# A change to a kernel

A Trainium2 kernel in raw Bass. Each change is traced through the code before it is run; then its result is given, and at the end why.

## The inputs

From the reference program:

~~~python
D_MODEL = 1024
BATCH = 1
SEQ = 512
DEPTH = 1
DEC_BATCH = 8
DEC_SEQ = 4
PAST_LEN = 4096
PAGE_SIZE = 128
GLA_HEADS = 4
GLA_DV = D_MODEL // (2 * GLA_HEADS)
GLA_DK = GLA_DV // 2
GLA_RANK = 16
GLA_TAU = 16.0
GLA_CHUNK = 64
GLA_WIDTH = GLA_HEADS * GLA_DV
NSA_HEADS = 8
NSA_KV_HEADS = 2
NSA_GROUP = NSA_HEADS // NSA_KV_HEADS
NSA_HEAD_DIM = D_MODEL // (2 * NSA_HEADS)
NSA_WIDTH = NSA_HEADS * NSA_HEAD_DIM
CMP_BLK = 32
CMP_STRIDE = 16
CMP_HIDDEN = 2 * NSA_HEAD_DIM
SLC_BLK = 64
SLC_TOP_N = 16
WINDOW = 512
NSA_QBLK = 64
FORCE_BONUS = 1e4
NEG = -1e30
MIX_WIDTH = GLA_WIDTH + NSA_WIDTH
D_FF = -(-8 * D_MODEL // (3 * 256)) * 256
ALPHA = (2 * DEPTH) ** 0.25
BETA = (8 * DEPTH) ** -0.25
KV_W = 2 * NSA_KV_HEADS * NSA_HEAD_DIM
IN_SIZES = (GLA_HEADS * GLA_DK, GLA_HEADS * GLA_DK, GLA_WIDTH, GLA_RANK, GLA_WIDTH,
            NSA_WIDTH, KV_W, KV_W, KV_W, 3 * NSA_HEADS)
IN_WIDTH = sum(IN_SIZES)
IN_SPLITS = tuple(int(v) for v in np.cumsum(IN_SIZES)[:-1])
~~~

The reference program's inputs, by name, type and shape:

~~~text
x_prompt: float32 [1, 512, 1024]
x_sample: float32 [8, 4, 1024]
state_gla: float32 [1, 8, 4, 64, 128]
cache_cmp_kv: float32 [1, 320, 128, 2, 2, 64]
cache_slc_kv: float32 [1, 320, 128, 2, 2, 64]
cache_win_kv: float32 [1, 8, 512, 2, 2, 64]
page_table: int32 [8, 32]
c_prompt: float32 [1, 1024]
c_sample: float32 [8, 1024]
ln_in_g: float32 [1024]
ln_in_b: float32 [1024]
w_ada: float32 [1, 1024, 6144]
b_ada: float32 [1, 6144]
w_in: float32 [1, 1024, 2856]
gla_w_a2: float32 [1, 16, 256]
gla_b_a: float32 [1, 256]
gla_norm_g: float32 [1, 128]
cmp_pe: float32 [1, 32, 2, 64]
cmp_w1: float32 [1, 2, 2048, 128]
cmp_b1: float32 [1, 2, 128]
cmp_w2: float32 [1, 2, 128, 64]
w_o: float32 [1, 1024, 1024]
ln1_g: float32 [1, 1024]
ln1_b: float32 [1, 1024]
w_ffn_in: float32 [1, 1024, 5632]
w_ffn_out: float32 [1, 2816, 1024]
ln2_g: float32 [1, 1024]
ln2_b: float32 [1, 1024]
~~~

## The kernel

This version passes the check below. Parts that the changes do not touch are left out, as marked.

~~~python
from contextlib import ExitStack
import concourse.bass as bass
from concourse import mybir
ALU = mybir.AluOpType
ACT = mybir.ActivationFunctionType
F32 = mybir.dt.float32
I32 = mybir.dt.int32
U32 = mybir.dt.uint32
AX = mybir.AxisListType
P = 128
D = 1024
KD = D // P
# ... lines 13 to 16 left out
NT = LP + LS
HALF = NT // 2
# ... lines 19 to 22 left out
GH, DK, DV = 4, 64, 128
RANK, TAU = 16, 16.0
CH = 32
NCH = LP // CH
NH, G, R, HD = 8, 2, 4, 64
ROWS = G * R * DS
# ... lines 29 to 42 left out
NQ = 32
NG = P // NQ
GELU_A, GELU_C = 0.7978845608028654, 0.044715
ZQG, ZKG, ZVG, ZRG, ZQN, ZKV = 0, 2, 4, 8, 12, 16
# ... lines 47 to 59 left out
S_IN = N_ADA1
# ... lines 61 to 65 left out
def build(nc, a, out):
    (y_t, gla_p, gla_s, cmp_p, cmp_s, slc_p, slc_s, win_p, win_s) = out
    gate_scr = nc.dram_tensor("gate_scr", (LS, R, G, 3), F32, kind="Internal").ap()
    with ExitStack() as ctx:
# ... lines 70 to 72 left out
        def sem(name):
            if name not in sems:
                sems[name] = ctx.enter_context(nc.semaphore(name))
            return sems[name]
        RX = sb("trunk", [P, KD * NT])
        RM = sb("mixreg", [P, KD * NT])
# ... lines 79 to 81 left out
        RC = sb("creg", [P, SPAN * KVW])
        RS = sb("sreg", [P, SPAN * KVW + 4 * KVW])
        X = RX[:, :].rearrange("p (k t) -> p k t", k=KD)
        XC = RM[:, :].rearrange("p (k t) -> p k t", k=KD)
        MIXT = XC
        U = RC[:, 0:KD * NT].rearrange("p (k t) -> p k t", k=KD)
        xsum = RC[:, 0:NT]
        SQ = RS[:, 0:KD * NT].rearrange("p (k t) -> p k t", k=KD)
        Z = RZ[:, :].rearrange("p (k t) -> p k t", k=ZT)
        HT = Z
# ... lines 92 to 95 left out
        ones = sb("ones", [P, P])
# ... lines 97 to 102 left out
        lnv = sb("lnv", [P, 6, KD])
# ... lines 104 to 129 left out
        same = sb("same", [P, QG, ROWS])
# ... lines 131 to 139 left out
        PS = ctx.enter_context(nc.psum_tensor("PS", [P, 8, 512], F32))
# ... lines 141 to 143 left out
        QW = NT // NG
        rows4 = rstd[:, 0:QW]
# ... lines 146 to 198 left out
        SBV = SBF.rearrange("p (t c x) -> p t c x", t=SPAN, c=2)
        WBF = RS[:, SPAN * KVW:SPAN * KVW + 4 * KVW]
        WBV = WBF.rearrange("p (t c x) -> p t c x", t=4, c=2)
# ... lines 202 to 228 left out
        IB = [[RS[:, 4864 + (4 * s + n) * HALF:4864 + (4 * s + n + 1) * HALF] for n in range(4)] for s in range(2)]
        def pair_banks(n):
            return [2 + 3 * (n % 2) + m for m in range(3)]
        FB = [[RS[:, (9 * s + n) * HALF:(9 * s + n + 1) * HALF] for n in range(5)] for s in range(2)]
# ... lines 233 to 240 left out
        KH = KF // 2
        LH, WH = KH * HALF, KH * P
        o2_order = (0, 2, 3, 1)
        def o2_in(n, m):
            j = o2_order.index(m)
            return (sem(f"ring_full{(S_F2 + j) % RING}"), 16 * ((S_F2 + 4 * (n // 2) + j) // RING + 1)) if n % 2 == 0 else (sem(f"x_in{j}"), 16 * (n // 2 + 2))
        wpair = [[ring[(S_F2 + o2_order.index(m)) % RING][:, 0:WH] for m in range(4)], [RC[:, 1024 + m * WH:1024 + (m + 1) * WH] for m in range(4)]]
        wpairk = [[w.rearrange("p (k c) -> p k c", c=P) for w in q] for q in wpair]
        S2 = [RS[:, m * WH:(m + 1) * WH] for m in range(4)]
        S2k = [x.rearrange("p (k c) -> p k c", c=P) for x in S2]
        HB = [[HT[:, a * KH:(a + 1) * KH, b * HALF:(b + 1) * HALF] for b in range(2)] for a in range(2)]
        T2 = [x.rearrange("p (k t) -> p k t", k=KH) for x in (RS[:, 22 * HALF:22 * HALF + LH], RM[:, 0:LH])]
        T2 = T2 + [HB[0][1], W1[:, :, :, :, :].rearrange("p a b j x -> p (a b j x)")[:, 0:LH].rearrange("p (k t) -> p k t", k=KH)]
        o2p1 = [RC[:, 6656 + n * HALF:6656 + (n + 1) * HALF] for n in range(2)]
        o2u2, o2u3, o2t12 = (RC[:, 6656 + n * HALF:6656 + (n + 1) * HALF] for n in range(2, 5))
        o2t22, o2t21 = (RM[:, LH + n * HALF:LH + (n + 1) * HALF] for n in range(2))
# ... lines 257 to 263 stand in the diff
        def block_differences(dst, b11, b12, b21, b22):
            return ((dst[0], b12, b11, ALU.subtract), (dst[1], b22, dst[0], ALU.subtract), (dst[2], b22, b12, ALU.subtract),
                    (dst[3], b21, dst[1], ALU.subtract))
        def taps(c):
            return [PS[:, 2 + c, n * XW:(n + 1) * XW].rearrange("p (g n) -> p g n", g=G) for n in range(2)]
        def middle(c):
            return PS[:, 5, c * XW:(c + 1) * XW].rearrange("p (g n) -> p g n", g=G)
        def matmul(o, lhsT, rhs, start, stop, **kw):
            return nc.tensor.matmul(o, lhsT, rhs, start=start, stop=stop, **kw)
        block = ctx.enter_context(nc.Block())
        @block.sync
        def _(sp):
            for n in range(4):
                sp.dma_start(X[:, 2 * n:2 * n + 2, :], a["x_t"][:, 2 * n:2 * n + 2, :]).then_inc(sem(f"x_in{n}"), 16)
            def stretch(src, base, count, views):
                full = count // RING
                with sp.Fori(0, full) as i:
                    for k in range(RING):
                        sp.wait_ge(sem("weights_used"), i * (2 * RING) + 2 * (base + k - RING + 1))
                        s = (base + k) % RING
                        sp.dma_start(views[s], src[bass.ds(i * RING + k, 1)].rearrange("o p x -> p (o x)")
                                     ).then_inc(sem(f"ring_full{s}"), 16)
                for n in range(base + full * RING, base + count):
                    sp.wait_ge(sem("weights_used"), 2 * (n - RING + 1))
                    sp.dma_start(views[n % RING], src[n - base]).then_inc(sem(f"ring_full{n % RING}"), 16)
            for n in range(RING):
                sp.dma_start(ring[n], a["w_ada"][n]).then_inc(sem(f"ring_full{n}"), 16)
            for n in range(RING, N_ADA1):
                sp.wait_ge(sem("weights_used"), 2 * (n - RING + 1))
                sp.dma_start(ring[n % RING], a["w_ada"][n]).then_inc(sem(f"ring_full{n % RING}"), 16)
            def turn_loads(i, slots):
                for k in slots:
                    for src, n in ((a["w_in"], S_IN + 2 * k), (a["w_ada"][N_ADA1:], S_IN + 2 * k + 1)):
                        sp.wait_ge(sem("weights_used"), i * 16 + 2 * (n - RING + 1))
                        sp.dma_start(ring[n % RING], src[bass.ds(i * RING + k, 1)].rearrange("o p x -> p (o x)")
# ... lines 299 to 303 left out
            sp.wait_ge(sem("weights_used"), 2 * (n - RING + 1))
            sp.dma_start(ring[n % RING][:, 0:KD * MISC], a["w_misc"]).then_inc(sem(f"ring_full{n % RING}"), 16)
            sp.wait_ge(sem("weights_used"), 2 * (n - RING + 2))
            sp.dma_start(ring[(n + 1) % RING], a["w_ada"][N_ADA1 + N_IN - 1]).then_inc(sem(f"ring_full{(n + 1) % RING}"), 16)
            sp.wait_ge(sem("weights_used"), 2 * S_O)
# ... lines 309 to 347 left out
            stretch(a["w_o"], S_O, N_O, ring)
            stretch(a["w_ada"][N_ADA1 + N_IN:], S_ADA3, N_ADA3, ring)
            stretch(a["w_f1"], S_F1, N_F1, ring)
            for n in range(N_F2):
                if n < RING:
                    sp.wait_ge(sem("weights_used"), 2 * (S_F2 + n - RING + 1))
                elif n % RING == 0:
# ... lines 355 to 364 stand in the diff
            nset = [0]
            def fill(t, v):
                nset[0] += 1
                nc.gpsimd.memset(t, v).then_inc(sem("pool_set"), 1)
                pool.wait_ge(sem("pool_set"), nset[0])
            fill(ident[:, :], 0.0)
            nc.gpsimd.affine_select(out=ident[:, :], in_=ident[:, :], compare_op=ALU.not_equal, fill=1.0, base=0, pattern=[[-1, P]],
                                    channel_multiplier=1).then_inc(sem("ident_ready"), 1)
            fill(ones[:, :], 1.0 / D)
            small = ((lnv, a["lnv"]), (bada, a["b_ada"]), (pe_t, a["pe"]), (cb1, a["b1"]), (w2, a["w2"]),
                     (wa2, a["wa2"]), (ba, a["ba"]), (gng, a["gng"]))
            for dst, src in small:
                pool.dma_start(dst[:], src).then_inc(sem("consts_in"), 16)
# ... lines 378 to 420 left out
            xs = X[:, :, LP:NT].rearrange("p (a k) (b q) -> p a k b q", a=2, q=DS)
            ms = mod[:, :, :, 1:NC].rearrange("p c (a k) b -> p c a k b", a=2)
            shp = [P, QT, DB, DS]
            def sample_u(nth, chunk, n):
                for a_ in range(2):
                    pool.wait_ge(sem("ln_h"), nth * KD + QT * (a_ + 1))
# ... lines 427 to 429 left out
            pool.wait_ge(sem("ln_var"), 1)
            w = wslot[S_IN % RING].rearrange("p (a k) (h c) -> p a h k c", a=2, h=2)
            pool.wait_ge(sem(f"ring_full{S_IN % RING}"), 16 * (S_IN // RING + 1))
            for n, (o, x, y, op) in enumerate(block_sums([SWI[:, 0, m] for m in range(4)], w[:, 0, 0], w[:, 1, 0], w[:, 0, 1], w[:, 1, 1])):
# ... lines 434 to 452 left out
            for lo in range(2):
                rows = slice(lo * DK, (lo + 1) * DK)
                for hp in range(2):
                    o = 3 * GW + (2 * hp + lo) * DB * LS
                    diag = RC[rows, o:o + DB * (LS + DS)].rearrange("p (b t) -> p b t", b=DB)[:, :, 0:DS]
                    nc.gpsimd.tensor_copy(diag, E[2][rows, hp, LP:NT].rearrange("p (b q) -> p b q", b=DB)).then_inc(sem("gla_vm"), 1)
# ... lines 459 to 514 left out
            nc.gpsimd.tensor_tensor(T2[0], HB[0][1], HB[0][0], ALU.subtract).then_inc(sem("u_s"), 1)
        @block.tensor
        def _(pe):
            def sum_mean(nth):
                pe.wait_ge(sem("x_sum"), (KD + 1) if nth == 1 else 3 * KD + 2)
                for h in range(2):
                    last = matmul(stat[0][:, h, :], ones[:, :], xsum[:, h * HALF:(h + 1) * HALF], True, True)
                last.then_inc(sem("ln_mean"), 1)
            def ln_mean():
# ... lines 524 to 528 left out
                last.then_inc(sem("ln_mean"), 1)
            def ln_var(nth):
                for k in range(KD):
                    pe.wait_ge(sem("ln_sq"), nth * KD + k + 1)
                    for q in range(NG):
                        last = matmul(PS[q * NQ:(q + 1) * NQ, 2, 0:QW], ones[:, 0:NQ], SQ[:, k, q * QW:(q + 1) * QW], k == 0, k == KD - 1)
                last.then_inc(sem("ln_var"), 1)
            def ln_spread(nth):
                pe.wait_ge(sem("ln_rstd"), nth + 1)
                for q in range(NG):
                    last = matmul(PS[:, q, 0:QW], ones[q * NQ:q * NQ + 1, :], rows4[q * NQ:q * NQ + 1, :], True, True)
                last.then_inc(sem("ln_bc"), 1)
# ... lines 541 to 551 left out
                last.then_inc(sem("weights_used"), 2)
# ... lines 553 to 590 left out
            def in_pair(n):
                a, b, c = pair_banks(n)
                slot = S_IN + 2 * n
# ... lines 594 to 596 left out
                def p2():
                    if n == 0:
                        pe.wait_ge(sem("ln_u"), KD // 2)
                        pe.wait_ge(sem("mod_one"), 3 + KD // 2)
                    pe.wait_ge(sem("blk_copy"), 2 * n + 1)
                    product(a, lambda q: w[:, QT + q, 0:P], lambda q: U[:, QT + q, 0:HALF], False).then_inc(sem("blk_prod"), 1)
# ... lines 603 to 608 left out
                last.then_inc(sem("blk_prod"), 1)
# ... lines 610 to 617 left out
                product(b, lambda q: sw[:, 1, q, :], lambda q: TW[:, 1, q, :], True).then_inc(sem("blk_prod"), 1)
# ... lines 619 to 622 left out
                product(c, lambda q: sw[:, 0, q, :], lambda q: TW[:, 0, q, :], True).then_inc(sem("blk_prod"), 1)
# ... lines 624 to 629 left out
                product(b, lambda q: sw[:, 2, q, :], lambda q: TW[:, 2, q, :], False).then_inc(sem("blk_prod"), 1)
                pe.wait_ge(sem("blk_copy"), 2 * n + 2)
                if n == 0:
                    pe.wait_ge(sem("u_s"), 8)
                product(c, lambda q: sw[:, 3, q, :], lambda q: U[:, QT + q, HALF:NT], False).then_inc(sem("blk_prod"), 1)
                pe.wait_ge(sem("blk_sum"), 5 * n + ISUM["u3"])
                product(b, lambda q: w[:, QT + q, P:2 * P], lambda q: TW[:, 3, q, :], False).then_inc(sem("weights_used"), 2)
            for n in range(N_IN):
# ... lines 638 to 643 left out
                    project(lambda c: wm[:, c, :], 1, U, MISC).then_inc(sem("weights_used"), 2)
                    row_turn(N_ADA1 + n - 1)
                slot = S_IN + 2 * n + 1
# ... lines 647 to 650 left out
                last.then_inc(sem("weights_used"), 2)
# ... lines 652 to 669 left out
            src = [ZVG + i for i in range(4)] + [ZKV + i for i in range(6)]
            for t in range(TT + 1):
# ... lines 672 to 679 left out
                bank = 4 - 4 * (t % 2)
# ... lines 681 to 735 left out
            def prompt_rows(h):
                hp, lo = h // 2, (h % 2) * DK
                for t in range(TT):
                    bank, o = rows_of(h, t)
                    matmul(PS[:, bank, o:o + P], ATT[:, h, t, :], VT[:, t, h * DV:(h + 1) * DV], t % 2 == 0, False, skip_group_check=True)
                for t in range(TT):
                    bank, o = rows_of(h, t)
# ... lines 743 to 839 left out
            def values(t):
# ... lines 841 to 844 left out
                for k in range(j + 1):
                    for q, c in ((0, 768 + P), (1, 1024 + P)):
                        rows = slice((g ^ q) * HD, (g ^ q) * HD + HD)
# ... lines 848 to 903 left out
            def batch(b, waited, more):
# ... lines 905 to 933 left out
                for n in range(9):
# ... lines 935 to 943 left out
                    for t in range(4):
                        src = SBV[:, 4 * n - 4 + t, 0, :] if n else WBV[:, t, 0, :]
# ... lines 946 to 985 left out
            for k in range(N_O):
                slot_ready(S_O, 0, k)
                for f in range(2):
# ... lines 989 to 994 left out
                    last.then_inc(sem("weights_used"), 1)
            pe.wait_ge(sem("x_res"), KD)
            sum_mean(1)
            first = N_ADA1 + N_IN
            for k in range(5):
# ... lines 1000 to 1002 left out
                if k == 1:
                    ln_var(1)
# ... lines 1005 to 1007 left out
                if k == 2:
                    ln_spread(1)
            def product(bank, w, src, start):
                for c in range(QT):
                    last = matmul(PS[:, bank, 0:HALF], w(c), src(c), start and c == 0, c == QT - 1, skip_group_check=not start)
                return last
            def ffn_in(i, slots):
                for k in slots:
# ... lines 1016 to 1020 left out
                    def p1():
# ... lines 1022 to 1026 left out
                        last.then_inc(sem("blk_prod"), 1)
                    def p2():
                        if head:
                            pe.wait_ge(sem("ln_u"), KD // 2 + KD)
                        pe.wait_ge(sem("blk_copy"), 2 * NPAIR + i * 2 * RING + 2 * k + 1)
                        product(a, lambda q: w[:, QT + q, 0, :], lambda q: U[:, QT + q, 0:HALF], False).then_inc(sem("blk_prod"), 1)
                    p1()
                    if head:
                        p2()
# ... lines 1036 to 1040 left out
                    product(b, lambda q: sw[:, 1, q, :], lambda q: TW[:, 1, q, :], True).then_inc(sem("blk_prod"), 1)
                    pe.wait_ge(sem("blk_sum"), ff_sums(i, k, "g2"))
                    product(c, lambda q: sw[:, 0, q, :], lambda q: TW[:, 0, q, :], True).then_inc(sem("blk_prod"), 1)
                    if not head:
                        p2()
                    pe.wait_ge(sem("blk_sum"), ff_sums(i, k + 2, "u2"))
                    if head:
                        pe.wait_ge(sem("blk_s"), 4 * NPAIR + 4)
                    product(b, lambda q: sw[:, 2, q, :], lambda q: TW[:, 2, q, :], False).then_inc(sem("blk_prod"), 1)
                    pe.wait_ge(sem("blk_copy"), 2 * NPAIR + i * 2 * RING + 2 * k + 2)
                    product(c, lambda q: sw[:, 3, q, :], lambda q: U[:, QT + q, HALF:NT], False).then_inc(sem("blk_prod"), 1)
                    pe.wait_ge(sem("blk_sum"), ff_sums(i, k + 2, "u3"))
                    product(b, lambda q: w[:, QT + q, 1, :], lambda q: TW[:, 3, q, :], False).then_inc(sem("weights_used"), 2)
            full = N_F1 // RING
            ffn_in(0, range(RING))
# ... lines 1056 to 1065 stand in the diff
                def slot(m):
                    pe.wait_ge(*o2_in(n, m))
                def s3():
                    pe.wait_ge(sem("blk_s"), BW2 + 4 if n == 0 else BW2 + 3 + 4 * (n + 1))
                    long_product(d, S2k[3], HB[1][1], True).then_inc(sem("blk_prod"), 1)
                if n == 0:
                    pe.wait_ge(sem("h_ready"), N_F1 - 1)
                elif n == 1:
                    pe.wait_ge(sem("h_ready"), N_F1)
                else:
                    pe.wait_ge(sem("blk_sum"), BS2 + 6 * (n - 1))
                slot(0)
# ... lines 1078 to 1086 stand in the diff
                else:
                    pe.wait_ge(sem("blk_s"), BW2 + 3 + 4 * (n + 1))
                long_product(b, S2k[1], T2[1], True).then_inc(sem("blk_prod"), 1)
                if n == 0:
                    pe.wait_ge(sem("u_s"), 17)
                long_product(c, S2k[0], T2[0], True).then_inc(sem("blk_prod"), 1)
                pe.wait_ge(sem("blk_sum"), BS2 + 6 * n + 1)
                if n == 0:
                    pe.wait_ge(sem("blk_s"), BW2 + 6)
# ... lines 1096 to 1112 stand in the diff
            def link(ins):
                step[0] += 1
                ins.then_inc(sem("act_step"), 1)
                act.wait_ge(sem("act_step"), step[0])
            def ln_act(nth):
                for k in range(KD):
                    act.wait_ge(sem("ln_cent"), nth * KD + k + 1)
                    nc.scalar.activation(SQ[:, k, :], XC[:, k, :], ACT.Square).then_inc(sem("ln_sq"), 1)
                act.wait_ge(sem("ln_rec"), nth + 1)
                nc.scalar.activation(rows4, rows4, ACT.Sqrt).then_inc(sem("ln_rstd"), 1)
            def modulated(nth, chunk, tiles):
                for k in tiles:
                    act.wait_ge(sem("ln_h"), nth * KD + k + 1)
                    nc.scalar.activation(U[:, k, 0:LP], X[:, k, 0:LP], ACT.Identity, bias=mod[:, chunk, k, 0:1],
                                         scale=mod[:, chunk + 1, k, 0:1]).then_inc(sem("ln_u"), 1)
            def residual(nth, k):
                nc.scalar.activation(X[:, k, :], X[:, k, :], ACT.Identity, bias=lna[:, 2 * nth + 1, k:k + 1],
                                     scale=lna[:, 2 * nth, k:k + 1]).then_inc(sem("x_alpha"), 1)
            act.dma_start(c_raw[:], a["c_t"]).then_inc(sem("c_in"), 16)
            act.wait_ge(sem("c_in"), 16)
            nc.scalar.activation(cth[:, :, :], c_raw[:, :, :], ACT.Tanh, scale=0.5).then_inc(sem("c_tanh"), 1)
            act.wait_ge(sem("consts_in"), 144)
            ln_act(0)
            act.wait_ge(sem("mod_one"), 3)
            modulated(0, 0, range(0, KD, 2))
            for n in range(NPAIR):
                first, _, third = pair_banks(n)
                p1, u2, u3, p5 = IB[n % 2]
                act.wait_ge(sem("blk_prod"), 6 * n + 1)
                nc.scalar.activation(p1, PS[:, first, 0:HALF], ACT.Copy).then_inc(sem("blk_copy"), 1)
                act.wait_ge(sem("blk_prod"), 6 * n + (3 if n else 4))
                nc.scalar.activation(p5, PS[:, third, 0:HALF], ACT.Copy).then_inc(sem("blk_copy"), 1)
                act.wait_ge(sem("blk_prod"), 6 * n + 4)
# ... lines 1146 to 1151 left out
            act.wait_ge(sem("weights_used"), 2 * (S_IN + 2 * N_IN - 2) + 2)
            nc.scalar.activation(halves(zM[:, :]), dense[1][0:MISC], ACT.Copy).then_inc(sem("dense_free"), 1)
            for h in range(2):
                act.wait_ge(sem("decay_x"), h + 1)
                nc.scalar.activation(halves(DM[:, h, :]), stat[h], ACT.Abs, bias=ba[:, h:h + 1]).then_inc(sem("decay_abs"), 1)
            act.wait_ge(sem("decay_abs"), 2)
            link(nc.scalar.activation(DL[:, :, :], DM[:, :, :], ACT.Exp, scale=-1.0))
            nc.scalar.activation(DM[:, :, :], DL[:, :, :], ACT.Ln, bias=1.0).then_inc(sem("decay_abs"), 1)
            def decay_exps():
                act.wait_ge(sem("gla_sums"), 5)
                for n, (src, s) in enumerate(((DM, 1.0), (DM, -1.0), (BC, 1.0), (DL, 1.0))):
                    nc.scalar.activation(E[n][:, :, :], src[:, :, :], ACT.Exp, scale=s / TAU).then_inc(sem("gla_exp"), 1)
            for t in range(TT + 1):
# ... lines 1165 to 1167 left out
                bank = 4 - 4 * (t % 2)
                for q, w in ((0, 512), (1, 512), (2, 256)):
                    act.wait_ge(sem("rows_t"), 3 * t + q + 1)
                    if q == 2:
                        nc.scalar.activation(GT[0:n, t, :], PS[0:n, bank + 2, 256:256 + MISC], ACT.Copy).then_inc(sem("gt"), 1)
                    nc.scalar.activation(VT[0:n, t, q * 512:q * 512 + w], PS[0:n, bank + q, 0:w], ACT.Copy).then_inc(sem("rows_ready"), 1)
            act.wait_ge(sem("gt"), TT + 1)
            nc.scalar.activation(GT[:, 0:TT, RANK:MISC], GT[:, 0:TT, RANK:MISC], ACT.Tanh, scale=0.5).then_inc(sem("gates_tanh"), 1)
            nc.scalar.activation(GT[0:LS, TT, RANK:MISC], GT[0:LS, TT, RANK:MISC], ACT.Tanh, scale=0.5).then_inc(sem("gates_tanh"), 1)
            def hidden_prompt(c):
                act.wait_ge(sem("cbias"), c + 1)
                nc.scalar.activation(HX[:, c, :, :].rearrange("p g n -> p (g n)"), PS[:, cmpp_bank[c], 0:2 * NCP], ACT.Identity,
                                     bias=cbias[:, c:c + 1]).then_inc(sem("cmpp_hx"), 1)
# ... lines 1181 to 1187 left out
            nc.scalar.activation(HG, HG, ACT.Tanh, scale=GELU_A).then_inc(sem("cmpp_tanh"), 1)
            act.wait_ge(sem("gla_att"), 1)
            nc.scalar.activation(TH, Z[:, ZRG:ZRG + GH, :], ACT.Tanh, scale=0.5).then_inc(sem("gla_th"), 1)
# ... lines 1191 to 1195 left out
            nc.scalar.activation(OSQ[:, 16, :], PS[:, 2, 0:P], ACT.Square).then_inc(sem("gla_sq"), 1)
# ... lines 1197 to 1206 left out
            nc.scalar.activation(gms[:, :], gms[:, :], ACT.Sqrt).then_inc(sem("gla_rstd"), 1)
# ... lines 1208 to 1210 left out
            def exponentials(t):
# ... lines 1212 to 1216 left out
                for q in range(2):
                    nc.scalar.activation(PB[t % 3][:, q * LP:q * LP + w], PS[:, 2 * g + q, 0:w], ACT.Exp, scale=HD ** -0.5,
                                         bias=pst[:, g, 1, q:q + 1], accum_out=pst[:, g, 2, q:q + 1]).then_inc(sem("nsa_exp"), 1)
# ... lines 1220 to 1230 left out
            def exponential(b, q, c0, w):
                act.wait_ge(sem("sc_max"), b * QG + QG)
                v = PSC[:, c0:c0 + w]
                nc.scalar.activation(v, v, ACT.Exp, bias=smx[:, 1, q:q + 1], accum_out=smx[:, 2, q:q + 1]).then_inc(sem("sc_exp"), 1)
# ... lines 1235 to 1256 left out
            def hidden_in(b, c, waited):
# ... lines 1258 to 1260 left out
                nc.scalar.activation(HXS.rearrange("p g (n e) -> p g n e", e=2)[:, :, :, 1], middle(c), ACT.Identity,
                                     bias=cbias[:, c:c + 1]).then_inc(sem("cmp_mid"), 1)
            def square(b, c, waited):
# ... lines 1264 to 1268 left out
                nc.scalar.activation(hgx, HXS[:, :, :], ACT.Square).then_inc(sem("cmp_sq"), 1)
            def tanh(b, c):
                act.wait_ge(sem("cmp_poly"), b * 2 + c + 1)
                nc.scalar.activation(hgx, hgx, ACT.Tanh, scale=GELU_A * GELU_C).then_inc(sem("cmp_tanh"), 1)
            def batch(b, odd, waited, more):
# ... lines 1274 to 1286 left out
                for u in range(2, 16):
# ... lines 1288 to 1298 left out
                    if u == 15:
                        act.wait_ge(sem("cmp_k"), b + 1)
                        nc.scalar.activation(kcT[:, 0:NCS], PS[:, 4, 0:NCS], ACT.Copy, scale=0.5).then_inc(sem("cmp_kev"), 1)
                act.wait_ge(sem("sc_cmax"), b + 1)
                nc.scalar.activation(PSC[0:ROWS, C_CMP:C_CMP + NCS], PSC[0:ROWS, C_CMP:C_CMP + NCS], ACT.Exp, bias=smx[0:ROWS, 1, 2:3],
# ... lines 1304 to 1324 left out
            ln_act(1)
            act.wait_ge(sem("mod_one"), 7 + KD // 2)
            modulated(1, 3, range(KD))
            def gate(i, n):
                for k in range(n):
                    a, b, c = ff_banks[k % 2]
                    p1, u2, u3, p5, g2 = FB[k % 2]
                    act.wait_ge(sem("blk_prod"), 6 * NPAIR + i * 6 * RING + 6 * k + 1)
                    nc.scalar.activation(p1, PS[:, a, 0:HALF], ACT.Copy).then_inc(sem("blk_copy"), 1)
                    act.wait_ge(sem("blk_prod"), 6 * NPAIR + i * 6 * RING + 6 * k + (4 if isinstance(i, int) and i + k == 0 else 3))
                    nc.scalar.activation(p5, PS[:, c, 0:HALF], ACT.Copy).then_inc(sem("blk_copy"), 1)
                    act.wait_ge(sem("blk_prod"), 6 * NPAIR + i * 6 * RING + 6 * k + 4)
                    nc.scalar.activation(FT[k % 2][:, 0:HALF], PS[:, a, 0:HALF], ACT.Tanh, scale=0.5).then_inc(sem("ff_th"), 1)
                    act.wait_ge(sem("blk_sum"), ff_sums(i, k + 2, "g2"))
                    nc.scalar.activation(FT[k % 2][:, HALF:NT], g2, ACT.Tanh, scale=0.5).then_inc(sem("ff_th"), 1)
# ... lines 1340 to 1342 left out
                        for x in (2 * k, 2 * k + 1):
                            residual(1, x)
            full = N_F1 // RING
            gate(0, RING)
            with act.Fori(1, full) as i:
                gate(i, RING)
            gate(full, N_F1 - full * RING)
# ... lines 1350 to 1359 stand in the diff
            def link(ins):
                step[0] += 1
                ins.then_inc(sem("dve_step"), 1)
                dve.wait_ge(sem("dve_step"), step[0])
            def ada_row(a_, n, bank, i=0):
                dve.wait_ge(sem("weights_used"), i * 16 + 2 * n + 2)
                if a_ >= 2 or not isinstance(i, int):
                    dve.wait_ge(sem("ada_t"), i * 4 + a_ - 1)
                nc.vector.tensor_copy(ada_rows[a_ % 2], PS[:, bank + a_ % 2, 0:2 * P]).then_inc(sem("ada_row"), 1)
            def ln_dve(nth, between=None):
                dve.wait_ge(sem("ln_mean"), nth + 1)
                for k in range(KD):
                    nc.vector.tensor_tensor(halves(XC[:, k, :]), halves(X[:, k, :]), stat[0], ALU.subtract).then_inc(sem("ln_cent"), 1)
                if between:
                    between(0)
                    between(1)
                dve.wait_ge(sem("ln_var"), nth + 1)
                link(nc.vector.tensor_scalar(rows4, PS[:, 2, 0:QW], 1e-5, float(D) ** -2, ALU.add, ALU.mult))
                nc.vector.reciprocal(rows4, rows4).then_inc(sem("ln_rec"), 1)
                if between:
                    between(2)
                dve.wait_ge(sem("ln_bc"), nth + 1)
                for k in range(KD):
                    nc.vector.tensor_tensor(quarters((X if nth < 2 else XC)[:, k, :]), quarters(XC[:, k, :]), PS[:, 0:NG, 0:QW], ALU.mult
                                            ).then_inc(sem("ln_h"), 1)
                    if between and k == 1:
                        between(3)
            def fold_gain(nth, chunk, n):
                shp = [P, KD, NC]
                gain, shift = (lnv[:, 2 * nth + m, :].unsqueeze(2).to_broadcast(shp) for m in range(2))
# ... lines 1390 to 1394 left out
            def mod_copy(i, t, c, bank):
                dve.wait_ge(sem("ada_t"), i * 4 + t)
                nc.vector.tensor_tensor(mod[:, bass.ds(c, 1), :, :].rearrange("p o k c -> p (o k) c"), pmods(bank),
# ... lines 1398 to 1400 left out
            link(nc.vector.memset(cs[:, :, :], 0.0))
            dve.wait_ge(sem("ident_ready"), 1)
            for q in range(NG):
                nc.vector.tensor_copy(fold[q * NQ:(q + 1) * NQ, :], ident[q * NQ:(q + 1) * NQ, q * NQ:q * NQ + NC]).then_inc(sem("fold"), 1)
            dve.wait_ge(sem("c_tanh"), 1)
            link(nc.vector.scalar_tensor_tensor(out=cth[:, :, :], in0=cth[:, :, :], scalar=1.0, in1=c_raw[:, :, :], op0=ALU.add, op1=ALU.mult))
            nc.vector.tensor_scalar(cs[:, :, 0:NC], cth[:, :, :], 0.5, None, ALU.mult).then_inc(sem("silu_c"), 1)
            dve.wait_ge(sem("ln_mean"), 1)
            for k in range(KD):
                nc.vector.tensor_tensor(halves(XC[:, k, :]), halves(X[:, k, :]), stat[0], ALU.subtract).then_inc(sem("ln_cent"), 1)
            ada_row(0, 0, 6)
            ada_row(1, 1, 6)
            dve.wait_ge(sem("ln_var"), 1)
            link(nc.vector.tensor_scalar(rows4, PS[:, 2, 0:QW], 1e-5, float(D) ** -2, ALU.add, ALU.mult))
            nc.vector.reciprocal(rows4, rows4).then_inc(sem("ln_rec"), 1)
            ada_row(2, 2, 6)
            dve.wait_ge(sem("ln_bc"), 1)
            for k in range(KD):
                nc.vector.tensor_tensor(quarters(X[:, k, :]), quarters(XC[:, k, :]), PS[:, 0:NG, 0:QW], ALU.mult).then_inc(sem("ln_h"), 1)
# ... lines 1420 to 1430 left out
            for k in range(1, KD, 2):
                nc.vector.tensor_scalar(U[:, k, 0:LP], X[:, k, 0:LP], mod[:, 1, k, 0:1], mod[:, 0, k, 0:1],
                                        ALU.mult, ALU.add).then_inc(sem("mod_one"), 1)
            def sums(n, w):
                for m, (o, x, y, op) in enumerate(block_sums([SWI[:, n % 2, m] for m in range(4)], w[:, 0, 0], w[:, 1, 0], w[:, 0, 1], w[:, 1, 1])):
                    nc.vector.tensor_tensor(o, x, y, op).then_inc(sem("blk_s"), 1)
                    dve.wait_ge(sem("blk_s"), 4 * n + m + 1)
            def row(n):
                dve.wait_ge(sem("weights_used"), 2 * (S_IN + 2 * n + 1) + 2)
                dve.wait_ge(sem("ada_t"), N_ADA1 + n - 1)
                nc.vector.tensor_copy(ada_rows[n % 2], PS[:, 0, 0:2 * P]).then_inc(sem("ada_row"), 1)
            def constants():
                nc.vector.tensor_scalar(lna[:, :, :], lnv[:, 0:4, :], ALPHA, None, ALU.mult).then_inc(sem("mod_one"), 1)
# ... lines 1444 to 1450 left out
                for q in range(DS):
                    rows = slice(q * ROWS, (q + 1) * ROWS)
# ... lines 1453 to 1468 left out
            for n in range(N_IN):
                if n < NPAIR:
                    _, second, third = (PS[:, m, 0:HALF] for m in pair_banks(n))
                    p1, u2, u3, p5 = IB[n % 2]
                    dve.wait_ge(sem("blk_copy"), 2 * n + 1)
                    dve.wait_ge(sem("blk_prod"), 6 * n + (2 if n else 3))
                    nc.vector.tensor_tensor(u2, p1, second, ALU.add).then_inc(sem("blk_sum"), 1)
                    if n + 1 < NPAIR:
                        slot = S_IN + 2 * n + 2
                        dve.wait_ge(sem(f"ring_full{slot % RING}"), 16 * (slot // RING + 1))
# ... lines 1479 to 1481 left out
                    dve.wait_ge(sem("blk_prod"), 6 * n + 5)
                    nc.vector.tensor_tensor(u3, p1, second, ALU.add).then_inc(sem("blk_sum"), 1)
                    dve.wait_ge(sem("blk_copy"), 2 * n + 2)
                    dve.wait_ge(sem("blk_sum"), 5 * n + ISUM["u3"])
                    nc.vector.tensor_tensor(Z[:, 2 * n + 1, HALF:NT], u3, p5, ALU.add).then_inc(sem("blk_sum"), 1)
                    dve.wait_ge(sem("blk_prod"), 6 * n + 6)
                    nc.vector.tensor_tensor(Z[:, 2 * n, HALF:NT], u2, third, ALU.add).then_inc(sem("blk_sum"), 1)
                    dve.wait_ge(sem("weights_used"), 2 * (S_IN + 2 * n) + 2)
                    nc.vector.tensor_tensor(Z[:, 2 * n + 1, 0:HALF], p1, second, ALU.add).then_inc(sem("blk_sum"), 1)
# ... lines 1491 to 1520 left out
            for lo, hi, n, w in ((0, LP, NCH, CH), (LP, NT, DB, DS)):
                b4 = BC[:, :, lo:hi].rearrange("p h (c i) -> p h c i", i=w)
                shp4 = [P, 2, n, w]
                nc.vector.tensor_tensor(DM[:, :, lo:hi].rearrange("p h (c i) -> p h c i", i=w), b4,
                                        b4[:, :, :, w // 2 - 1:w // 2].to_broadcast(shp4), ALU.subtract).then_inc(sem("gla_sums"), 1)
                nc.vector.tensor_tensor(DL[:, :, lo:hi].rearrange("p h (c i) -> p h c i", i=w),
                                        b4[:, :, :, w - 1:w].to_broadcast(shp4), b4, ALU.subtract).then_inc(sem("gla_sums"), 1)
# ... lines 1528 to 1544 left out
            for h2 in range(2):
                for c in range(4):
                    rows = slice(c * CH, (c + 1) * CH)
# ... lines 1548 to 1701 left out
            def output(b):
                dve.wait_ge(sem("o_t"), b + 1)
                for g in range(G):
                    rows = slice(g * HD, (g + 1) * HD)
# ... lines 1706 to 1813 left out
            nc.vector.memset(xsum, 0.0).then_inc(sem("x_sum"), 1)
            dve.wait_ge(sem("x_alpha"), KD)
            for f in range(KD):
                dve.wait_ge(sem("weights_used"), 2 * S_O + f + 1)
                if f:
                    dve.wait_ge(sem("x_res"), f)
# ... lines 1820 to 1828 left out
                nc.vector.tensor_tensor(x[:, LP:NT], x[:, LP:NT], rstd[:, 0:LS], ALU.add).then_inc(sem("x_res"), 1)
                dve.wait_ge(sem("x_res"), f + 1)
                dve.wait_ge(sem("x_sum"), f + 1)
                nc.vector.tensor_tensor(xsum, xsum, x, ALU.add).then_inc(sem("x_sum"), 1)
            dve.wait_ge(sem("x_res"), KD)
# ... lines 1834 to 1836 left out
            for n, (o, x, y, op) in enumerate(block_differences([TW[:, m] for m in range(4)], ub[:, 0, 0], ub[:, 0, 1], ub[:, 1, 0], ub[:, 1, 1])):
# ... lines 1838 to 1845 left out
            def weight_sums(i, k):
                slot = (S_F1 + k) % RING
                w = wslot1[slot].rearrange("p (a k) h c -> p a h k c", a=2)
                dve.wait_ge(sem(f"ring_full{slot}"), i * 16 + 16 * ((S_F1 + k) // RING + 1))
                for n, (o, x, y, op) in enumerate(block_sums([SW[:, k % 2, m] for m in range(4)], w[:, 0, 0], w[:, 1, 0], w[:, 0, 1], w[:, 1, 1])):
                    nc.vector.tensor_tensor(o, x, y, op).then_inc(sem("blk_s"), 1)
                    dve.wait_ge(sem("blk_s"), 4 * NPAIR + i * 4 * RING + 4 * k + n + 1)
            def hidden(i, n, more):
                for k in range(n):
                    a, b, c = (PS[:, m, 0:HALF] for m in ff_banks[k % 2])
                    p1, u2, u3, p5, g2 = FB[k % 2]
                    up, gw, th = FU[k % 2], FW[k % 2], FT[k % 2]
                    dve.wait_ge(sem("blk_copy"), 2 * NPAIR + i * 2 * RING + 2 * k + 1)
                    dve.wait_ge(sem("blk_prod"), 6 * NPAIR + i * 6 * RING + 6 * k + (3 if isinstance(i, int) and i + k == 0 else 2))
                    nc.vector.tensor_tensor(u2, p1, b, ALU.add).then_inc(sem("blk_sum"), 1)
# ... lines 1861 to 1865 left out
                    dve.wait_ge(sem("blk_prod"), 6 * NPAIR + i * 6 * RING + 6 * k + 5)
                    nc.vector.tensor_tensor(u3, p1, b, ALU.add).then_inc(sem("blk_sum"), 1)
                    dve.wait_ge(sem("blk_sum"), ff_sums(i, k + 2, "u3"))
                    dve.wait_ge(sem("blk_copy"), 2 * NPAIR + i * 2 * RING + 2 * k + 2)
                    nc.vector.tensor_tensor(up[:, HALF:NT], u3, p5, ALU.add).then_inc(sem("blk_sum"), 1)
                    dve.wait_ge(sem("blk_sum"), ff_sums(i, k + 2, "u2"))
                    dve.wait_ge(sem("blk_prod"), 6 * NPAIR + i * 6 * RING + 6 * k + 6)
                    nc.vector.tensor_tensor(g2, u2, c, ALU.add).then_inc(sem("blk_sum"), 1)
                    dve.wait_ge(sem("weights_used"), i * 8 + 2 * S_F1 + 2 * k + 2)
                    nc.vector.tensor_tensor(up[:, 0:HALF], p1, b, ALU.add).then_inc(sem("blk_sum"), 1)
# ... lines 1876 to 1887 left out
            dve.wait_ge(sem("weights_used"), 2 * S_F2)
            nc.vector.memset(xsum, 0.0).then_inc(sem("x_sum"), 1)
            def pair_sums(n):
# ... lines 1891 to 1893 left out
                for m, (o, x, y, op) in enumerate(block_sums(S2, w[0], w[1], w[2], w[3])):
                    nc.vector.tensor_tensor(o, x, y, op).then_inc(sem("blk_s"), 1)
                    dve.wait_ge(sem("blk_s"), BW2 + 4 * n + m + 1 + (3 if n else 0))
            def residual_half(f, h, part):
                x, ga = X[:, f, :], mod[:, 5, f, :]
                lo, hi = ((0, HALF), (HALF, LP))[h]
                last = nc.vector.scalar_tensor_tensor(out=x[:, lo:hi], in0=part[:, 0:hi - lo], scalar=ga[:, 0:1], in1=x[:, lo:hi],
                                                      op0=ALU.mult, op1=ALU.add)
                if h == 0:
                    last.then_inc(sem("res_free"), 1)
                    adds[1] += 1
                    dve.wait_ge(sem("res_free"), KD + 4 + adds[1])
                else:
                    t = rstd[:, 0:LS].rearrange("p (b q) -> p b q", q=DS)
                    nc.vector.tensor_tensor(t, part[:, LP - HALF:HALF].rearrange("p (b q) -> p b q", q=DS),
                                            ga[:, 1:NC].unsqueeze(2).to_broadcast([P, DB, DS]), ALU.mult).then_inc(sem("res_free"), 1)
                    adds[1] += 1
                    adds[2] += 1
                    dve.wait_ge(sem("res_free"), KD + 4 + adds[1])
                    nc.vector.tensor_tensor(x[:, LP:NT], x[:, LP:NT], rstd[:, 0:LS], ALU.add).then_inc(sem("x_res"), 1)
                    dve.wait_ge(sem("x_res"), KD + adds[2])
                adds[0] += 1
# ... lines 1916 to 1921 stand in the diff
            for m, (x, y) in ((1, (HB[1][1], T2[0])), (2, (HB[1][1], HB[0][1])), (3, (HB[1][0], T2[1]))):
                nc.vector.tensor_tensor(T2[m], x, y, ALU.subtract).then_inc(sem("blk_s"), 1)
                dve.wait_ge(sem("blk_s"), BW2 + 4 + m)
            for n in range(KD // 2):
                a, b, c, d = (PS[:, m, 0:HALF] for m in o2_banks[n % 2])
                p1 = o2p1[n % 2]
# ... lines 1928 to 1935 stand in the diff
                dve.wait_ge(sem("blk_prod"), o2_product(n, "s0"))
                partial(2, o2t12, o2u2, c)
                if n == 0:
                    partial(3, o2t12, o2t12, d)
                    residual_half(0, 1, o2t12)
                dve.wait_ge(sem("blk_prod"), o2_product(n, "s2"))
                partial(4 - (n > 0), o2u3, p1, b)
                partial(5 - (n > 0), o2t22, o2u3, c)
                residual_half(2 * n + 1, 1, o2t22)
                if n:
# ... lines 1946 to 1958 stand in the diff
    import concourse.bacc as bacc
    from concourse import mybir as mb
    from concourse.bass_utils import run_bass_kernel_spmd
    v = {k: np.asarray(x) for k, x in inputs.items()}
    def rows(m):
        return m.reshape(-1, KD, P).transpose(2, 1, 0)
    def tiles(w, per):
# ... lines 1966 to 1972 left out
    q_n = q_n.reshape(D, G, R, HD).transpose(0, 2, 1, 3).reshape(D, -1)
    g_n = g_n.reshape(D, G, R, 3).transpose(0, 2, 1, 3).reshape(D, -1)
# ... lines 1975 to 1977 left out
    w_o = np.concatenate([w_o[:GH * DV], w_o[GH * DV:].reshape(G, R, HD, D).transpose(1, 0, 2, 3).reshape(-1, D)])
    f1 = v["w_ffn_in"][0].reshape(KD, P, 2, KF, P).transpose(3, 1, 0, 2, 4).reshape(KF, P, -1)
    f2 = v["w_ffn_out"][0].reshape(2, KF // 2, P, KD, P).transpose(3, 0, 2, 1, 4).reshape(2 * KD, P, -1)
    ins = {
        "x_t": rows(np.concatenate([v["x_prompt"].reshape(LP, D), v["x_sample"].reshape(LS, D)])),
        "c_t": rows(np.concatenate([v["c_prompt"], v["c_sample"]])),
        "w_ada": tiles(v["w_ada"][0], 2), "b_ada": vec(v["b_ada"][0]).reshape(P, 6, KD),
        "lnv": np.stack([vec(v[n].reshape(-1)) for n in ("ln_in_g", "ln_in_b", "ln1_g", "ln1_b", "ln2_g", "ln2_b")], 1),
# ... lines 1986 to 2002 left out
    outs = [nc.dram_tensor(f"out_{i}_dram", s, F32, kind="ExternalOutput").ap() for i, s in enumerate(_OUTS)]
# ... lines 2004 to 2006 left out
    y = y.transpose(2, 1, 0).reshape(NT, D)
    kv = (2, G, HD)
    return (y[:LP].reshape(1, LP, D), y[LP:].reshape(DB, DS, D), gp.reshape(1, 1, GH, DK, DV), gs.reshape(1, DB, GH, DK, DV),
            cp.reshape(1, 1, LP, *kv), c_s.reshape(1, DB, DS, *kv), slp.reshape(1, 1, LP, *kv), sls.reshape(1, DB, DS, *kv),
            wp.reshape(1, 1, LP, *kv), ws.reshape(1, DB, WIN, *kv))
~~~

## The check

Each version is built for the chip and then run in the instruction-level simulator with its race detector on. The run must end, and the outputs must be finite and agree with the reference within bounds. A version can fail by a data race, a semaphore race, a deadlock, NaN or inf, wrong values, a read of memory that it has not written, or a refusal by the build. The simulator fills memory that was never written with NaN and refuses most reads of bytes that still belong to an earlier tile.

## Change 1, to the kernel above

~~~diff
--- before.py
+++ after.py
@@ -257,7 +257,8 @@
         o2_banks = ((3, 4, 5, 6), (7, 0, 1, 2))
         BP2, BC2, BS2, BW2 = 6 * NPAIR + 6 * N_F1, 2 * NPAIR + 2 * N_F1, 5 * NPAIR + 14 + 7 * N_F1, 4 * NPAIR + 4 * N_F1
         def o2_product(n, name):
-            return BP2 + 6 * n + (("p1", "p2", "s3", "s1", "s0", "s2") if n == 0 else ("p1", "p2", "s1", "s0", "s2", "s3")).index(name) + 1
+            order = {0: ("p1", "p2", "s3", "s1", "s0", "s2"), KD // 2 - 1: ("p1", "s1", "s0", "s2", "s3", "p2")}.get(n, ("p1", "p2", "s1", "s0", "s2", "s3"))
+            return BP2 + 6 * n + order.index(name) + 1
         def block_sums(dst, a11, a12, a21, a22):
             return ((dst[0], a21, a22, ALU.add), (dst[1], dst[0], a11, ALU.subtract), (dst[2], a11, a21, ALU.subtract),
                     (dst[3], a12, dst[1], ALU.subtract))
@@ -355,10 +356,12 @@
                     sp.wait_ge(sem("weights_used"), 2 * S_F2 + 8 * (n // RING - 1))
                 pair, m = n // RING, o2_order[n % RING]
                 sp.dma_start(wpair[pair % 2][m], a["w_f2"][4 * pair + m]).then_inc(o2_in(pair, m)[0], 16)
-            for k in range(0, KD, 2):
-                sp.wait_ge(sem("ln_x"), k + 2)
-                sp.dma_start(y_t[:, k:k + 2, :], X[:, k:k + 2, :]).then_inc(sem("y_out"), 16)
-            sp.wait_ge(sem("y_out"), 16 * (KD // 2))
+            for n, h in enumerate((1, 0)):
+                t = slice(h * HALF, (h + 1) * HALF)
+                for k in range(0, KD, 2):
+                    sp.wait_ge(sem("ln_x"), n * KD + k + 2)
+                    sp.dma_start(y_t[:, k:k + 2, t], X[:, k:k + 2, t]).then_inc(sem("y_out"), 16)
+            sp.wait_ge(sem("y_out"), 16 * KD)
             sp.wait_ge(sem("winc_out"), 16)
         @block.gpsimd
         def _(pool):
@@ -1056,10 +1059,27 @@
             with pe.Fori(1, full) as i:
                 ffn_in(i, range(RING))
             ffn_in(full, range(N_F1 - full * RING))
-            def long_product(bank, w, src, start):
+            def long_product(bank, w, src, start, between=None, at=None):
                 for q in range(KH):
                     last = matmul(PS[:, bank, 0:HALF], w[:, q, :], src[:, q, :], start and q == 0, q == KH - 1, skip_group_check=not start)
+                    if q == at:
+                        between(1)
                 return last
+            def half_mean(h):
+                pe.wait_ge(sem("x_sum"), 3 * KD + 2 - 2 * h)
+                matmul(PS[:, 3 + h, 0:HALF], ones[:, :], xsum[:, h * HALF:(h + 1) * HALF], True, True).then_inc(sem("ln_mean"), 1)
+            def half_var(h):
+                for k in range(KD):
+                    pe.wait_ge(sem("ln_sq"), (3 - h) * KD + k + 1)
+                    for q in (2 * h, 2 * h + 1):
+                        last = matmul(PS[q * NQ:(q + 1) * NQ, 5 + h, 0:QW], ones[:, 0:NQ], SQ[:, k, q * QW:(q + 1) * QW], k == 0, k == KD - 1)
+                last.then_inc(sem("ln_var"), 1)
+            def half_spread(h):
+                pe.wait_ge(sem("ln_rstd"), 4 - h)
+                for j in range(2):
+                    q = 2 * h + j
+                    last = matmul(PS[:, 7 * h, j * QW:(j + 1) * QW], ones[q * NQ:q * NQ + 1, :], rows4[q * NQ:q * NQ + 1, :], True, True)
+                last.then_inc(sem("ln_bc"), 1)
             def ffn_out(n):
                 a, b, c, d = o2_banks[n % 2]
                 w = wpairk[n % 2]
@@ -1078,9 +1098,13 @@
                 long_product(a, w[0], HB[0][0], True).then_inc(sem("blk_prod"), 1)
                 if n == 0:
                     pe.wait_ge(sem("h_ready"), N_F1)
-                slot(1)
-                pe.wait_ge(sem("blk_copy"), BC2 + n + 1)
-                long_product(a, w[1], HB[1][0], False).then_inc(sem("blk_prod"), 1)
+                def p2(between=None):
+                    slot(1)
+                    pe.wait_ge(sem("blk_copy"), BC2 + n + 1)
+                    long_product(a, w[1], HB[1][0], False, between, 6 if between else None).then_inc(sem("blk_prod"), 1)
+                last_pair = n == KD // 2 - 1
+                if not last_pair:
+                    p2()
                 if n == 0:
                     s3()
                     pe.wait_ge(sem("blk_s"), BW2 + 5)
@@ -1096,17 +1120,19 @@
                 long_product(b, S2k[2], T2[2], False).then_inc(sem("blk_prod"), 1)
                 if n:
                     s3()
+                if last_pair:
+                    p2(half_mean)
                 pe.wait_ge(sem("blk_sum"), BS2 + 6 * n + (3 if n else 4))
                 if n == 0:
                     pe.wait_ge(sem("blk_s"), BW2 + 7)
                 slot(3)
-                long_product(b, w[3], T2[3], False).then_inc(sem("weights_used"), 8)
+                long_product(b, w[3], T2[3], False, half_var if last_pair else None, 5 if last_pair else None).then_inc(sem("weights_used"), 8)
             for n in range(KD // 2):
                 ffn_out(n)
-            pe.wait_ge(sem("x_res"), 2 * KD)
-            sum_mean(2)
-            ln_var(2)
-            ln_spread(2)
+            half_spread(1)
+            half_mean(0)
+            half_var(0)
+            half_spread(0)
         @block.scalar
         def _(act):
             step = [0]
@@ -1350,10 +1376,26 @@
             for n in range(KD // 2):
                 act.wait_ge(sem("blk_prod"), o2_product(n, "p1"))
                 nc.scalar.activation(o2p1[n % 2], PS[:, o2_banks[n % 2][0], 0:HALF], ACT.Copy).then_inc(sem("blk_copy"), 1)
-            ln_act(2)
-            for k in range(KD):
-                act.wait_ge(sem("ln_h"), 2 * KD + k + 1)
-                nc.scalar.activation(X[:, k, :], XC[:, k, :], ACT.Identity, bias=lnv[:, 5, k:k + 1], scale=lnv[:, 4, k:k + 1]).then_inc(sem("ln_x"), 1)
+            def half_squares(h):
+                t = slice(h * HALF, (h + 1) * HALF)
+                for k in range(KD):
+                    act.wait_ge(sem("ln_cent"), (3 - h) * KD + k + 1)
+                    nc.scalar.activation(SQ[:, k, t], XC[:, k, t], ACT.Square).then_inc(sem("ln_sq"), 1)
+            def half_root(h):
+                r = rows4[h * 2 * NQ:(h + 1) * 2 * NQ, :]
+                act.wait_ge(sem("ln_rec"), 4 - h)
+                nc.scalar.activation(r, r, ACT.Sqrt).then_inc(sem("ln_rstd"), 1)
+            def half_out(h):
+                t = slice(h * HALF, (h + 1) * HALF)
+                for k in range(KD):
+                    act.wait_ge(sem("ln_h"), (3 - h) * KD + k + 1)
+                    nc.scalar.activation(X[:, k, t], XC[:, k, t], ACT.Identity, bias=lnv[:, 5, k:k + 1], scale=lnv[:, 4, k:k + 1]).then_inc(sem("ln_x"), 1)
+            half_squares(1)
+            half_root(1)
+            half_squares(0)
+            half_out(1)
+            half_root(0)
+            half_out(0)
         @block.vector
         def _(dve):
             step = [0]
@@ -1916,6 +1958,21 @@
                 dve.wait_ge(sem("x_sum"), KD + 1 + adds[0])
                 part_of = slice(h * HALF, (h + 1) * HALF)
                 nc.vector.tensor_tensor(xsum[:, part_of], xsum[:, part_of], x[:, part_of], ALU.add).then_inc(sem("x_sum"), 1)
+            def half_centre(h):
+                t = slice(h * HALF, (h + 1) * HALF)
+                dve.wait_ge(sem("ln_mean"), 4 - h)
+                for k in range(KD):
+                    nc.vector.tensor_tensor(XC[:, k, t], X[:, k, t], PS[:, 3 + h, 0:HALF], ALU.subtract).then_inc(sem("ln_cent"), 1)
+            def half_rows(h):
+                rows = slice(h * 2 * NQ, (h + 1) * 2 * NQ)
+                dve.wait_ge(sem("ln_var"), 4 - h)
+                link(nc.vector.tensor_scalar(rows4[rows, :], PS[rows, 5 + h, 0:QW], 1e-5, float(D) ** -2, ALU.add, ALU.mult))
+                nc.vector.reciprocal(rows4[rows, :], rows4[rows, :]).then_inc(sem("ln_rec"), 1)
+            def half_scaled(h):
+                t = slice(h * HALF, (h + 1) * HALF)
+                dve.wait_ge(sem("ln_bc"), 4 - h)
+                for k in range(KD):
+                    nc.vector.tensor_tensor(XC[:, k, t], XC[:, k, t], PS[:, 7 * h, 0:HALF], ALU.mult).then_inc(sem("ln_h"), 1)
             adds = [0, 0, 0]
             pair_sums(0)
             dve.wait_ge(sem("u_s"), 17)
@@ -1928,8 +1985,10 @@
                 def partial(m, o, x, y):
                     nc.vector.tensor_tensor(o, x, y, ALU.add).then_inc(sem("blk_sum"), 1)
                     dve.wait_ge(sem("blk_sum"), BS2 + 6 * n + m)
-                dve.wait_ge(sem("blk_prod"), o2_product(n, "p2"))
-                residual_half(2 * n, 0, a)
+                last_pair = n == KD // 2 - 1
+                if not last_pair:
+                    dve.wait_ge(sem("blk_prod"), o2_product(n, "p2"))
+                    residual_half(2 * n, 0, a)
                 dve.wait_ge(sem("blk_copy"), BC2 + n + 1)
                 dve.wait_ge(sem("blk_prod"), o2_product(n, "s1"))
                 partial(1, o2u2, p1, b)
@@ -1946,13 +2005,21 @@
                     dve.wait_ge(sem("blk_prod"), o2_product(n, "s3"))
                     partial(5, o2t12, o2t12, d)
                     residual_half(2 * n, 1, o2t12)
-                if n + 1 < KD // 2:
+                if last_pair:
+                    half_centre(1)
+                    dve.wait_ge(sem("blk_prod"), o2_product(n, "p2"))
+                    residual_half(2 * n, 0, a)
+                    half_rows(1)
+                else:
                     pair_sums(n + 1)
+                t21 = o2u2 if last_pair else o2t21
                 dve.wait_ge(sem("weights_used"), 2 * S_F2 + 8 * (n + 1))
-                partial(6, o2t21, p1, b)
-                residual_half(2 * n + 1, 0, o2t21)
-            dve.wait_ge(sem("x_res"), 2 * KD)
-            ln_dve(2)
+                partial(6, t21, p1, b)
+                residual_half(2 * n + 1, 0, t21)
+            half_centre(0)
+            half_scaled(1)
+            half_rows(0)
+            half_scaled(0)
 _OUTS = [(P, KD, NT), (GH, DK, DV), (DB, GH, DK, DV), (LP, KVW), (LS, KVW), (LP, KVW), (LS, KVW), (LP, KVW), (DB, WIN, KVW)]
 def kernel(**inputs):
     import numpy as np
~~~

### Trace

1. The hunks, in order.
- `o2_product`: pair 3 gets its own `blk_prod` order, p1, s1, s0, s2, s3, p2.
- SP tail: `y_t` goes out as 8 half-column DMAs, half 1 first. Semaphores `ln_x`, `y_out`.
- PE helpers: `long_product` can call `between(1)` after matmul `at`. `half_mean` uses bank 3+h, `half_var` bank 5+h, `half_spread` bank 7h.
- `ffn_out`: in pair 3, p2 moves after s3 and carries `half_mean(1)`; the w[3] product carries `half_var(1)`.
- PE tail: `half_spread(1)`, `half_mean(0)`, `half_var(0)`, `half_spread(0)`.
- ACT tail: squares, root and output per half, on SQ, rows4, X.
- DVE helpers: `half_centre`, `half_rows`, `half_scaled` on XC, rows4.
- DVE pair 3: p2's residual moves late; `t21 = o2u2`; new tail.

2. Sizes. LP=512 and LS=32, so NT=544, HALF=272, QW=136. D_FF=2816, KF=22, KH=11, LH=2992, WH=1408. `o2_banks[1]` = (7,0,1,2) serves pair 3, (3,4,5,6) pair 2.

3. Does the PE order for pair 3 match `o2_product`? PE issues p1 (bank 7), s1 (bank 0), s0 (bank 1), s2 (bank 0), s3 (bank 2), then `p2(half_mean)`. These are 1 to 6 in the new tuple. DVE waits s1, s0, s2, s3, and p2 only after `half_centre(1)`. ACT waits p1, index 1. The counts agree.

4. `x_sum` count. `lnv`-1 leaves 1+8=9, and the memset before the second projection makes 10. Each of 16 half-residuals adds one, giving 26, the old wait. `half_mean(1)` waits 3*8+2-2=24, i.e. 14 residuals. Pairs 0 to 2 give 12; pair 3 then does `residual_half(7,1,o2t22)` and `residual_half(6,1,o2t12)`, giving 14. All eight half-1 sums are in, and only half-0 sums remain, which write other columns of xsum. `half_mean(0)` waits 26. Closed. The dynamic `adds` lists keep the `res_free` and `x_res` waits in step with the new order.

5. Is there a cycle at p2? PE stops after q=6 for x_sum 24. DVE reaches 24 after s1, s0, s2, s3, all issued before p2. It then waits ln_mean 4-1=3, posted at that stop; two earlier norms gave 2. DVE centres, then waits p2, which PE finishes with q=7..10. No cycle.

6. In the w[3] product, PE first waits blk_sum BS2+18+3, posted by `partial(3, o2u3, p1, b)` before the x_sum adds. After q=5 it waits ln_sq 17..24. ACT posts those after ln_cent 17..24, which DVE posted in `half_centre(1)` before any later wait. DVE then waits ln_var 3, posted inside the product, and next weights_used 2*S_F2+32, posted at its end. No cycle.

7. Tail by hand. DVE `half_rows(1)` posts ln_rec 3; ACT `half_root(1)` waits 4-1=3 and posts ln_rstd 3; PE `half_spread(1)` waits 3 and posts ln_bc 3. DVE adds residual 16, PE posts ln_mean 4, DVE centres half 0 (ln_cent 25..32), ACT squares (ln_sq 25..32), PE posts ln_var 4. DVE `half_scaled(1)` needs ln_bc 3 and posts ln_h 17..24 for `half_out(1)`. Then ln_rec 4, ln_rstd 4, ln_bc 4 and ln_h 25..32 follow. ACT places `half_squares(0)` before `half_out(1)`; its input comes from `half_centre(0)`, before `half_scaled(1)` on DVE. It ends. `link` increments and waits through the same running count, so a second use is harmless.

8. Buffers under XC. XC is RM[0:4352]; T2[1] is RM[0:2992]. Does `half_centre(1)` overwrite a live operand? T2[1] is read only by s1, and DVE has waited s1 of pair 3. `o2t22`, RM[2992:3264], is exactly half 1 of k=5; its last reader is `residual_half(7,1,...)`, whose later DVE waits precede centring. The late sum goes to `o2u2` in RC, last read by `partial(2, o2t12, o2u2, c)`. Closed.

9. Buffers under SQ, RS[0:4352]. S2 fills RS[0:5632] and is read through s3, which DVE waited before ln_cent let ACT write. T2[0] starts at RS[5984]. p2 reads HB[1][0] in Z and w[1] in RC; the last product reads T2[3] in W1 and RC[5248:6656]. No overlap.

10. rows4 aliases `rstd[:, 0:LS]`, scratch of the h=1 residuals. Both h=1 residuals of pair 3, with their x_res waits, precede `half_rows(1)`; the remaining h=0 residuals do not touch it. Each half uses 64 partitions, 64 to 127 or 0 to 63, on DVE, ACT and PE alike.

11. PSUM banks. `half_mean(1)` writes bank 4: pair 2's final read was `partial(6)`, before x_sum 24. Bank 6 was pair 2's s3, read earlier. Bank 7 is read by `residual_half(6,0,a)`, before ln_rec 3, and so before `half_spread(1)`. Banks 3 and 5 are pair 2's. Bank 0 is read by `partial(6, t21, p1, b)` before `half_centre(0)`, and `half_spread(0)` follows ln_rstd 4. Does a start in the middle of an open product clear its bits? The Trainium skill's PSUM page says a start clears one bank in the quadrants written, and banks 4 and 6 differ from the open 7 and 0. The variance groups lie in separate quadrants.

12. Do the two spread matmuls collide? Previously each q had its own bank, `PS[:, q, 0:QW]`; now q=2 (row 64) and q=3 (row 96) both write bank 7, at columns 0:136 and 136:272. The PSUM page says TensorE writes from different row tiles into one bank and quadrant can collide on the chip. They are consecutive K=1 matmuls with no wait between them. As stored data they are disjoint and issue in order on one engine; the second start clears bits, not the first's values. Whether the check models concurrent row tiles is not shown. This stays open, a real hazard on silicon.

13. Values. bank 7 columns 0:272 hold quarters 2 and 3, matching XC columns 272:544. The scale (var+eps)/D², reciprocal, root, times 1/D gives the same rstd. WAR on XC: PE waited every ln_sq before the variance that leads to ln_bc, so `half_scaled` follows the squares' reads.

14. Output. ln_x starts at 0; half 1 waits 2,4,6,8 and half 0 10,12,14,16, matching ACT's order. 8 DMAs give y_out 128 = 16*KD. DMAs of half 1 read columns that nothing writes afterwards.

15. Forecast: every count and alias closes. The riskiest new overwrite, XC over T2[1] during the last pair, is closed by the wait on s1. The remaining risk is the shared bank of the two row tiles in `half_spread`, which would show as a PSUM conflict. A pass is the likelier result.

Verdict before the run: it passes the check (chance of passing: 82 in 100).

### Result

The version failed with a data race.

~~~text
PsumBankConflict: PSUM bank conflict (core 0): PE WRITE(PS) and the earlier PE WRITE(PS) both use PSUM bank 7, partitions 0-31, and nothing orders them: the earlier instruction is PE instruction #4316 and engine PE is only synchronized with PE instructions through #4310. PSUM collision: two Tensor Engine matmuls from different row tiles (stationary operands at SBUF partitions 64 and 96, tiling mode 32x128) write the same PSUM bank quadrant (partitions 0-127 and 0-127) without ordering. The PE array runs different row tiles of one tiling mode concurrently; on trn2 this is NRT error 1004 (PSUM_COLLISION) at 4 or more fp32 columns per matmul and silently wrong sums at 1-2 columns.
Prior Instruction I-4659 :  PE Matmult wait:S[ln_rstd]>=3 out=[dt.float32@PS_set+3584:[[4096, 128], [1, 136]]] in=[dt.float32@rstd_set+34816:[[544, 1], [1, 136]], dt.float32@ones_set+8192:[[128, 1], [1, 128]]] start_tensor_calc=True stop_tensor_calc=True tile_size=(32, 128) tile_position=(64, 0) 
Current Instruction I-4660 :  PE Matmult out=[dt.float32@PS_set+3720:[[4096, 128], [1, 136]]] in=[dt.float32@rstd_set+52224:[[544, 1], [1, 136]], dt.float32@ones_set+12288:[[128, 1], [1, 128]]] start_tensor_calc=True stop_tensor_calc=True tile_size=(32, 128) tile_position=(96, 0)  update:S[ln_bc]++1
~~~

## Trying a fix

Step 12 found this. In `half_spread(1)` the `ones` rows at partitions 64 and 96 are the row tiles of I-4659 and I-4660, both writing bank 7 at +3584 and +3720, unordered. Each needs its own bank; `half_spread(0)` repeats the slip in bank 0.

~~~diff
--- before.py
+++ after.py
@@ -1079,5 +1079,5 @@
                 for j in range(2):
                     q = 2 * h + j
-                    last = matmul(PS[:, 7 * h, j * QW:(j + 1) * QW], ones[q * NQ:q * NQ + 1, :], rows4[q * NQ:q * NQ + 1, :], True, True)
+                    last = matmul(PS[:, 6 * h + j, 0:QW], ones[q * NQ:q * NQ + 1, :], rows4[q * NQ:q * NQ + 1, :], True, True)
                 last.then_inc(sem("ln_bc"), 1)
             def ffn_out(n):
@@ -1973,5 +1973,6 @@
                 dve.wait_ge(sem("ln_bc"), 4 - h)
                 for k in range(KD):
-                    nc.vector.tensor_tensor(XC[:, k, t], XC[:, k, t], PS[:, 7 * h, 0:HALF], ALU.mult).then_inc(sem("ln_h"), 1)
+                    xc = XC[:, k, t].rearrange("p (j x) -> p j x", x=QW)
+                    nc.vector.tensor_tensor(xc, xc, PS[:, 6 * h:6 * h + 2, 0:QW], ALU.mult).then_inc(sem("ln_h"), 1)
             adds = [0, 0, 0]
             pair_sums(0)
~~~

Half 1 now spreads into banks 6 and 7, half 0 into 0 and 1, so no two row tiles share a bank. The new risk is reuse: `half_rows(1)` reads bank 6 before `ln_rec` 3, hence before `ln_rstd` 3; bank 1's last read precedes `half_centre(1)`. `half_scaled` reads the two banks as quarters in the same order. No count changes. The unrun tail could still hide a fault, but a pass is likely. Chance of passing: 90 in 100.

The patched version passed the check.

The run confirms the separate banks inside the whole program, and both halves share the edited lines; it was not run on a chip. The patch cures the fault and adds no wait. It gives up only the packing into one bank: each half's spread now takes two. The cause's "Each needs its own bank" is too strong, since a semaphore wait between the two matmuls would also order them.

## Why change 1 failed

The deciding rule is in the message and on the Trainium skill's PSUM page: different row tiles may not access one bank at the same time, and software must order them. Disjoint columns do not help. The kernel before the change was protected by `PS[:, q, 0:QW]` in `ln_spread`, one bank for each q.

A run of the failing version on the chip would go wrong: the page records error 1004 for such writes at four or more fp32 columns.

The trace in hindsight. Step 12 went wrong at its close. It found the pair and called it "a real hazard on silicon", then left it open because "Whether the check models concurrent row tiles is not shown". Step 15 still forecast a pass. The PSUM page gives the rule and a measured error for it, and the check runs a race detector.

Step 12's "issue in order on one engine" is true but does not keep the two writes apart: the Trainium skill's TensorE page has matmuls of different row tiles overlapping in the array, starting about 4 ns apart, though they complete in order.

Step 12 named only the half with rows 64 and 96. The other half had the same pair in bank 0, from rows 0 and 32, and the patched version mends it through the same lines.

Step 8's "T2[1] is read only by s1" is not exact: the Vector loop before the pairs also reads `T2[1]` to make `T2[3]`. That read comes earlier than `half_centre(1)`, and the Vector engine waits for its own `blk_s` increment right after it, so the conclusion stands.

To carry over. When a change packs outputs of TensorE matmuls into one PSUM bank and quadrant, compare the start partitions of their stationary operands: different row tiles of one tiling mode need separate banks or an ordering between them, even at disjoint columns.
